# A change to a kernel

A Trainium2 kernel in raw Bass. Each change is traced through the code before it is run; then its result is given, and at the end why.

## The inputs

From the reference program:

~~~python
D_MODEL = 1024
BATCH = 1
SEQ = 512
DEPTH = 2
DEC_BATCH = 1
DEC_SEQ = 64
PAST_LEN = 512
CHUNK = 64
NORM_EPS = 1e-6
GLA_HEADS = 4
GLA_DV = D_MODEL // 2 // GLA_HEADS
GLA_DK = GLA_DV // 2
GLA_K = GLA_HEADS * GLA_DK
GLA_V = GLA_HEADS * GLA_DV
GLA_LR = 16
GLA_GATE_NORMALIZER = 16.0
RWKV_N = 64
RWKV_C = D_MODEL // 2
RWKV_HEADS = RWKV_C // RWKV_N
RWKV_W_LR = 64
RWKV_A_LR = 64
RWKV_G_LR = 128
RWKV_GN_EPS = 64e-5
GLA_COLS = 2 * GLA_K + 2 * GLA_V + GLA_LR
RWKV_COLS = 3 * RWKV_C + RWKV_W_LR + RWKV_A_LR + RWKV_G_LR
IN_COLS = GLA_COLS + RWKV_COLS
MIX_WIDTH = GLA_V + RWKV_C
D_FF = 2816
CONV_W = 3
kernel_name = 'hymba_gla_rwkv7_convffn_stream_step'
_drawn_inputs = setup_inputs
def setup_inputs(seed: int = 0) -> dict:
    key = jax.random.key(seed)
    ks = jax.random.split(key, 30)
    f32 = jnp.float32
    def nrm(k, shape, s):
        return jax.random.normal(k, shape, f32) * s
    return {
        'x_prompt': nrm(ks[0], (BATCH, SEQ, D_MODEL), 1.0),
        'x_sample': nrm(ks[1], (DEC_BATCH, DEC_SEQ, D_MODEL), 1.0),
        'state_gla': nrm(ks[2], (DEPTH, DEC_BATCH, GLA_HEADS, GLA_DK, GLA_DV), 0.1),
        'state_rwkv': nrm(ks[3], (DEPTH, DEC_BATCH, RWKV_HEADS, RWKV_N, RWKV_N), 0.1),
        'state_rwkv_shift': nrm(ks[4], (DEPTH, DEC_BATCH, RWKV_COLS), 1.0),
        'cache_ffn_conv': nrm(ks[5], (DEPTH, DEC_BATCH, CONV_W - 1, D_FF), 1.0),
        'norm_mix': 1.0 + nrm(ks[6], (DEPTH, D_MODEL), 0.02),
        'w_in': nrm(ks[7], (DEPTH, D_MODEL, IN_COLS), D_MODEL ** -0.5),
        'gla_gate_w2': nrm(ks[8], (DEPTH, GLA_LR, GLA_K), GLA_LR ** -0.5),
        'gla_gate_b': nrm(ks[9], (DEPTH, GLA_K), 0.1),
        'gla_norm_w': 1.0 + nrm(ks[10], (DEPTH, GLA_DV), 0.02),
        'rwkv_mu': jax.random.uniform(ks[11], (DEPTH, RWKV_COLS), f32),
        'rwkv_w0': nrm(ks[12], (DEPTH, RWKV_C), 0.5),
        'rwkv_w2': nrm(ks[13], (DEPTH, RWKV_W_LR, RWKV_C), 0.1),
        'rwkv_a0': nrm(ks[14], (DEPTH, RWKV_C), 0.1),
        'rwkv_a2': nrm(ks[15], (DEPTH, RWKV_A_LR, RWKV_C), 0.1),
        'rwkv_g2': nrm(ks[16], (DEPTH, RWKV_G_LR, RWKV_C), RWKV_G_LR ** -0.5),
        'rwkv_k_k': 0.85 + nrm(ks[17], (DEPTH, RWKV_C), 0.05),
        'rwkv_k_a': 1.0 + nrm(ks[18], (DEPTH, RWKV_C), 0.05),
        'rwkv_r_k': nrm(ks[19], (DEPTH, RWKV_HEADS, RWKV_N), 0.1),
        'rwkv_ln_w': 1.0 + nrm(ks[20], (DEPTH, RWKV_C), 0.02),
        'rwkv_ln_b': nrm(ks[21], (DEPTH, RWKV_C), 0.01),
        'w_out': nrm(ks[22], (DEPTH, MIX_WIDTH, D_MODEL), MIX_WIDTH ** -0.5),
        'norm_ffn': 1.0 + nrm(ks[23], (DEPTH, D_MODEL), 0.02),
        'ffn_w_up': nrm(ks[24], (DEPTH, D_MODEL, 2 * D_FF), D_MODEL ** -0.5),
        'ffn_conv_w': nrm(ks[25], (DEPTH, CONV_W, D_FF), CONV_W ** -0.5),
        'ffn_conv_b': nrm(ks[26], (DEPTH, D_FF), 0.01),
        'ffn_w_down': nrm(ks[27], (DEPTH, D_FF, D_MODEL), D_FF ** -0.5),
        'norm_final': 1.0 + nrm(ks[28], (D_MODEL,), 0.02),
    }
def setup_inputs(seed=0):
    import zlib
    import numpy as np
    out = dict(_drawn_inputs(seed))
    spreads = {}
    factors = {'gla_norm_w': 4.079,
     'rwkv_k_k': 14.052,
     'rwkv_ln_w': 5.299,
     'rwkv_ln_b': 21.455,
     'ffn_conv_b': 6.909,
     'norm_final': 7.498}
    for name, (base, spread) in spreads.items():
        noise = np.random.default_rng([zlib.crc32(name.encode()), seed]).standard_normal(out[name].shape)
        drawn = base * np.exp(spread * noise) if base else spread * noise
        out[name] = __import__('jax').numpy.asarray(drawn.astype(out[name].dtype))
    for name, factor in factors.items():
        out[name] = (out[name] * factor).astype(out[name].dtype)
    return out
~~~

## The kernel

This version passes the check below. Parts that the changes do not touch are left out, as marked.

~~~python
from contextlib import ExitStack
import concourse.bass as bass
from concourse import mybir
F32 = mybir.dt.float32
F32R = mybir.dt.float32r
BF16 = mybir.dt.bfloat16
ALU = mybir.AluOpType
ACT = mybir.ActivationFunctionType
P = 128
D = 1024
SEQ = 512
DEC = 64
DEPTH = 2
TOK = SEQ + DEC
C = 64
HT = TOK // 2
NCH = TOK // C
# ... lines 18 to 22 left out
NP = RC // P
GLA_COLS = 2 * GK + 2 * GV + 16
RWKV_COLS = 3 * RC + 256
RT = RWKV_COLS // P
# ... lines 27 to 66 left out
PRE_DV = ["zc", "zg", "lr", "kk0", "kk1", "cum0", "kk2", "cum1", "kk3", "cum2", "cum3", "nl0", "nm0", "nl1", "nm1", "mx0",
          "nl2", "nm2", "mx1", "ka0", "k0", "nl3", "nm3", "mx2", "ka1", "k1", "mx3", "ka2", "k2", "ka3", "k3", "z0", "az0", "z1", "az1",
          "nk0", "b0", "rk0", "bt0", "kt0", "at0", "rt0", "pl0", "nk1", "b1", "rk1", "bt1", "kt1",
          "at1", "rt1", "pl1", "nk2", "b2", "cg0", "cg1", "sc0", "sc1", "rk2", "bv0", "bt2", "kt2",
          "at2", "rt2", "pl2", "nk3", "bv1", "b3", "rk3", "bt3", "kt3", "at3", "rt3", "pl3",
          "qe0", "ke0", "el0", "bv2", "qe1", "ke1", "el1", "bv3"]
F_DV = ["pad", "l0", "l1", "c1", "c2", "h0", "h1", "hl"]
# ... lines 74 to 80 stand in the diff
PE_B = ["Zc", "Z", "Yc", "Z1", "Z2", "U", "S"]
AC_B = ["Zc", "Yc", "Z1", "U"]
DV_B = ["Z", "W", "Sa", "St"]
DV_A = ["Y"]
PE_G = ["scores", "tok", "out", "state"]
AC_G = ["tok", "oE", "oO"]
# ... lines 87 to 93 left out
O_AT = {0: 0, 2: 1, 4: 2, 6: 3, 7: 4}
Y_AT = {2: 0, 4: 1, 6: 2, 7: 3}
N_Y = len(Y_AT)
STATS = ["o0", "m0", "o1", "v0", "m1", "o2", "v1", "m2", "o3", "v2", "v3"]
LAST = NCH - 1
# ... lines 99 to 101 left out
def program(nc, x_prompt, x_sample, state_gla, state_rwkv, state_rwkv_shift, cache_ffn_conv,
# ... lines 103 to 106 left out
    with ExitStack() as ctx:
        def sb(name, shape, dt=F32, scope=ctx):
            return scope.enter_context(nc.sbuf_tensor(name, shape, dt))
        def sem(name):
            return ctx.enter_context(nc.semaphore(name))
# ... lines 112 to 154 left out
        staged = flat[:, 0:3 * NP * C].rearrange("p (a h t) -> p a h t", a=3, h=NP)
# ... lines 156 to 172 left out
        tok = [cut([P, 2, 3, 2, C]) for _ in range(2)]
        DET = [cut([P, 2, 2, 3, C]) for _ in range(2)]
# ... lines 175 to 205 left out
        RW = sb("RW", [P, RT + 2 * NP, TOK])
        R, KK, KA = RW[:, 0:RT], RW[:, RT:RT + NP], RW[:, RT + NP:RT + 2 * NP]
# ... lines 208 to 213 left out
        PS = [ctx.enter_context(nc.psum_tensor(f"ps{i}", [P, 1024], F32)) for i in range(4)]
        def bank(b):
            return PS[b // 2][:, 512 * (b % 2):512 * (b % 2) + 512]
        gr = [bank(0), bank(1)]
        tk = [bank(2), bank(3)]
# ... lines 219 to 229 left out
        def pair3(ap, n=C):
            return ap.rearrange("p (a b) -> p a b", b=n)
# ... lines 232 to 259 left out
        n_hi = sem("n_hi")
        n_lo = sem("n_lo")
        r_scaled, r_own, r_pad, r_out = sem("r_scaled"), sem("r_own"), sem("r_pad"), sem("r_out")
        silu_done = sem("silu_done")
        pre_pe = sem("pre_pe")
        pre_act = sem("pre_act")
# ... lines 266 to 272 stand in the diff
        pe_e, ac_e, dv_e, o_last = sem("pe_e"), sem("ac_e"), sem("dv_e"), sem("o_last")
        po_b = sem("po_b")
        po_s = sem("po_s")
        ac_r, dv_r = sem("ac_r"), sem("dv_r")
        pe_o, ac_o, dv_o, po_o = sem("pe_o"), sem("ac_o"), sem("dv_o"), sem("po_o")
        mo_hi, mo_lo, my_hi, my_lo = sem("mo_hi"), sem("mo_lo"), sem("my_hi"), sem("my_lo")
# ... lines 279 to 287 left out
        def pre(order, l, name):
            return l * len(order) + order.index(name) + 1
        def nth(order, n, name):
            return n * len(order) + order.index(name) + 1
# ... lines 292 to 299 left out
        def _(sp):
            def load(s, k, dst, src):
                sp.wait_ge(w_lo[s], k)
                sp.dma_start(dst, src).then_inc(w_loaded[s], 16)
# ... lines 304 to 306 left out
            def x_block(b):
                t0, w = BLOCKS[b]
                src = x_sample[0] if b == 0 else x_prompt[0, t0 - DEC:t0 - DEC + w, :]
                sp.dma_start(xin[0:w, b, :], src).then_inc(x_loaded[b], 16)
# ... lines 311 to 316 left out
            for l in range(0, DEPTH):
                def rows(name, src):
                    t, o, n = (rows_a, *ROWS_A[name]) if name in ROWS_A else (rows_b, *ROWS_B[name])
                    sp.dma_start(t[o:o + n, :], src).then_inc(rows_loaded, 16)
# ... lines 321 to 404 left out
        def _(po):
            e = nc.gpsimd
            n = 0
            def const(ins):
# ... lines 409 to 411 left out
                po.wait_ge(consts, n)
# ... lines 413 to 447 left out
            def split(s, k, width):
                po.wait_ge(w_hi[s], k + 1)
                e.tensor_tensor(wlo[s][:, 0:width], raw[s][:, 0:width], whi[s][:, 0:width].bitcast(F32),
                                ALU.subtract).then_inc(w_lo[s], 1)
            def spare_split(k):
                po.wait_ge(w_hi[0], k + 1)
# ... lines 454 to 457 left out
            po.wait_ge(w_lo[0], 1)
# ... lines 459 to 461 left out
            for l in range(0, DEPTH):
                def bonus_rest(p):
                    po.wait_ge(pre_act, pre(PRE_AC, l, f"bi{p}"))
# ... lines 465 to 467 left out
                for it in range(1 if l == 0 else 0, RT // 2):
                    for s in range(2):
                        split(s, turn(s, l, PAIRS["rwkv"] + it), KT * P)
                for it in range(0, GT // 2):
                    for s in range(2):
# ... lines 473 to 478 stand in the diff
                    n = l * NCH + j
                    for X, N in ((0, "A"), (1, "B")):
                        po.wait_ge(dv_f, nth(DV_F, n, "E"))
                        e.tensor_tensor(DET[1][:, X, :, 1, :], DET[0][:, X, :, 0, :],
                                        ident2[:, :].unsqueeze(1).broadcast_to([P, 2, C]), ALU.add).then_inc(po_f, 1)
                def group(g):
                    c0, w = GROUPS[g][0] * C, GROUPS[g][1] * C
                    return l * len(GROUPS) + g, slice(c0, c0 + w)
                def finish_o(g):
                    m, cc = group(g)
                    po.wait_ge(silu_done, (l + 1) * NP)
                    po.wait_ge(dv_o, l * len(GROUPS) + g + 1)
                    e.tensor_tensor(G[:, 4:8, cc], G[:, 4:8, cc], G[:, 8:12, cc], ALU.mult).then_inc(po_o, 1)
                def finish_y(g):
                    m, cc = l * N_Y + g, group(g)[1]
                    po.wait_ge(pre_act, pre(PRE_AC, l, "g3"))
                    po.wait_ge(dv_y, nth(DV_Y, m, "yn3"))
# ... lines 496 to 511 stand in the diff
                        stage(i + 2)
                    if i >= 1 and i % 2 == 1:
                        finish_o(i // 2)
                        if i >= 3:
                            finish_y(i // 2 - 1)
# ... lines 517 to 529 left out
        def _(pe):
# ... lines 531 to 555 left out
            def dense(s, k, hi, lo, kts, ready=None, first=0, step=1, spare=False):
                pe.wait_ge(w_lo[s], k + 1)
                pe.wait_ge(psum_free[s], k)
                for kt in range(kts):
                    if ready is not None:
                        pe.wait_ge(ready, first + step * (kt + 1))
# ... lines 562 to 590 left out
            for l in range(0, DEPTH):
# ... lines 592 to 601 left out
                def act(name):
                    pe.wait_ge(pre_act, pre(PRE_AC, l, name))
                def dve(name):
                    pe.wait_ge(pre_dve, pre(PRE_DV, l, name))
# ... lines 606 to 677 left out
                HEADS = (slice(0, C), slice(C, 2 * C))
                def all_four(X):
                    for hp in range(2):
                        for q in range(2):
                            yield hp, q, 2 * X + q, HEADS[hp], HEADS[q]
                def front(sem_, order, j, name):
                    pe.wait_ge(sem_, nth(order, l * NCH + j, name))
                back = glas = front
                def gram(j):
                    cc = bass.ds(j * C, C)
                    if j > 0:
                        front(dv_f, DV_F, j - 1, "L5B")
                    if j > 0 and j != 2:
                        back(ac_b, AC_B, j - 1, "Zc")
                    for X in range(2):
                        for b in range(2):
                            at = (2 * X + b) * P
                            for hp, q, p, own, tok_half in all_four(X):
                                src = R[own, 4 + p, cc] if b else KA[own, p, cc]
                                e.matmul(gr[hp][tok_half, at:at + P], src, RW[own, p:p + RT + 1:RT, cc], start=True, stop=True)
                        for hp, q, p, own, tok_half in all_four(X):
                            mm = e.matmul(tk[hp][tok_half, 384 + X * C:384 + (X + 1) * C], KK[own, p, cc], KA[own, p, cc],
                                          start=True, stop=True)
                    mm.then_inc(pe_f, 1)
                def tokens(j):
                    front(po_s, PO_S, j, "kv")
                    front(dv_f, DV_F, j, "D")
                    for a in range(3):
                        for X in range(2):
                            mm = e.transpose(tk[X][:, a * P:(a + 1) * P],
                                             staged[:, a, 2 * X:2 * X + 2, :].rearrange("p q t -> p (q t)"), ident[:, :])
# ... lines 709 to 735 stand in the diff
                        for X in range(2):
                            n = 2 * hp + X
                            yield n, hp, X, out[:, n * C:(n + 1) * C]
                def carried(i):
                    cc = bass.ds(i * C, C)
                    front(ac_f, AC_F, i, "L4B")
# ... lines 742 to 745 left out
                    for X in range(2):
                        for hp, q, p, own, tok_half in all_four(X):
                            mm = e.matmul(gr[hp][tok_half, X * C:(X + 1) * C], KK[own, p, cc], St[own, p, :],
                                          start=True, stop=True)
                    mm.then_inc(pe_b, 1)
                def carried_y(i):
                    cc = bass.ds(i * C, C)
                    glas(dv_g, DV_G, i, "Sa")
                    if i > 0:
                        back(dv_a, DV_A, i - 1, "Y")
                    for p in range(NP):
                        for h in HEADS:
# ... lines 758 to 764 stand in the diff
                        back(dv_a, DV_A, i - 1, "Y")
                    for n, hp, X, o in solved(zb):
                        for h in HEADS:
                            mm = e.matmul(o[h], EK[i % 2][h, hp, X, 1, C:2 * C], tok[i % 2][h, X, 2, hp, :],
                                          start=True, stop=True)
                    mm.then_inc(pe_b, 2 if i == 1 else 1)
                def solve_z1(i):
                    back(dv_b, DV_B, i, "Z")
                    front(dv_f, DV_F, i, "L5B")
                    for n, hp, X, o in solved(zb[:, 256:512]):
                        for h in HEADS:
                            mm = e.matmul(o[h], Tf[i % 2][h, n, :], Z[h, n, :], start=True, stop=True)
                    mm.then_inc(pe_b, 2 if i == 1 else 1)
                def solve_z2(i):
                    back(ac_b, AC_B, i, "Z1")
                    for n, hp, X, o in solved(zb):
                        for h in HEADS:
                            mm = e.matmul(o[h], EK[i % 2][h, hp, X, 0, C:2 * C], Z1[h, n, :], start=True, stop=True)
                    mm.then_inc(pe_b, 1)
                def solve_u(i):
                    back(dv_b, DV_B, i, "W")
                    for n, hp, X, o in solved(zb[:, 256:512]):
                        for h in HEADS:
# ... lines 788 to 895 left out
                def chunk_mean(i, out, src):
                    return e.matmul(pair3(out), mean64[:, :], src, start=True, stop=True).then_inc(pe_e, 1)
# ... lines 898 to 902 left out
                for i in range(-1, LAST):
                    j = i + 1
                    po_, py = O_AT.get(i), Y_AT.get(i)
# ... lines 906 to 1003 left out
                for h in range(HALVES):
                    for it in range(0, FT):
                        for s in range(2):
                            first = h == 0 and it == 0 and s == 0
# ... lines 1008 to 1012 left out
                    for it in range(0, KT // 2):
                        for s in range(2):
                            first = it == 0 and s == 0
# ... lines 1016 to 1043 left out
        def _(ac):
# ... lines 1045 to 1067 left out
            def added(l, pair, c, width, after, rows=False, ready=False):
                for k in range(KT):
# ... lines 1070 to 1075 left out
                    if c is not None:
# ... lines 1077 to 1079 left out
                        else:
                            square(c, k)
                            e.activation(xg[:, k, :], x[:, k, :], ACT.Copy, scale=gain(c, k)).then_inc(n_t, 1)
# ... lines 1083 to 1086 left out
                    if rows and k == 2:
                        ac.wait_ge(rows_turned, l + 1)
                        ac.wait_ge(stored, l * 64)
                        e.activation(rowout[0:2 * RT, 0, :], PS[3][0:2 * RT, 0:P], ACT.Copy).then_inc(rows_copied, 1)
# ... lines 1091 to 1115 left out
            e.activation(nrs[:, :], PS[2][:, 0:TOK], ACT.Copy).then_inc(n_rs, 2)
            for l in range(0, DEPTH):
                def pe_(name):
                    ac.wait_ge(pre_pe, pre(PRE_PE, l, name))
                def dve(name):
                    ac.wait_ge(pre_dve, pre(PRE_DV, l, name))
                def mine(name):
                    ac.wait_ge(pre_act, pre(PRE_AC, l, name))
                def cells(ap):
                    return ap.rearrange("p (c t) -> p c t", t=CP)[:, :, 1:CP]
                def decays(p):
                    if p == 0:
                        dve("cum3")
                    e.activation(pair3(T[p][:, 0:TOK]), cells(cum[:, p, :]), ACT.Exp, scale=KAPPA).then_inc(pre_act, 1)
                    mine(f"pi{p}")
                    e.activation(cum[:, p, :], cum[:, p, :], ACT.Exp, scale=-KAPPA).then_inc(pre_act, 1)
                def round_rows(p, ready, name, free):
# ... lines 1133 to 1138 left out
                    for b, part in enumerate("hi"):
                        e.activation(rest_hi[b], G[:, 8 + p, b * HT:(b + 1) * HT], ACT.Copy).then_inc(pre_act, 1)
# ... lines 1141 to 1144 left out
                for t in range(0, RT):
# ... lines 1146 to 1153 left out
                    e.activation(T[2 + s][:, 0:TOK], T[s][:, 1:1 + TOK], ACT.Copy, scale=one_mu[:, j:j + 1]).then_inc(r_own, 1)
                    e.activation(last_rows[:, :, j:j + 1], T[s][:, 64:TOK + 1:SEQ].unsqueeze(2), ACT.Copy).then_inc(r_own, 1)
# ... lines 1156 to 1161 left out
                    if 3 <= t < 7:
# ... lines 1163 to 1169 left out
                        e.activation(KA[:, p, :], PS[3][:, 0:TOK], ACT.Sigmoid, bias=pcol("a0", p)).then_inc(pre_act, 1)
# ... lines 1171 to 1188 left out
                def copy_gate(p):
                    dve(f"pl{p}")
                    pe_(f"g{p}")
                    e.activation(gate[:, p, :], PS[3][:, 0:TOK], ACT.Copy).then_inc(pre_act, 1)
# ... lines 1193 to 1195 left out
                for t in range(0, GT):
# ... lines 1197 to 1212 left out
                    if t in (4, 5):
                        q = t - 4
                        dve(f"sc{q}")
                        e.activation(pair3(Ei[:, q, :]), cells(cg[:, q, :]), ACT.Exp, scale=-1.0 / 16).then_inc(pre_act, 1)
# ... lines 1217 to 1226 left out
                    if t == 10:
                        bonus_bias(2)
                bonus_bias(3)
                copy_gate(3)
                def step(sem_, order, j, name):
                    ac.wait_ge(sem_, nth(order, l * NCH + j, name))
# ... lines 1233 to 1246 stand in the diff
                        e.activation(Zc.rearrange("p (h x) t -> p h (x t)", h=2),
                                     PS[0].rearrange("p (h n) -> p h n", h=2)[:, :, 0:2 * C], ACT.Copy).then_inc(ac_b, 1)
                def copy_carried_y(i):
                    if i != 1:
                        step(pe_b, PE_B, i, "Yc")
                        e.activation(Yc[:, :, :], pair3(gb[:, 0:4 * C]), ACT.Copy).then_inc(ac_b, 1)
                def copy_back(i, name, dst, src):
                    step(pe_b, PE_B, i, name)
                    e.activation(dst, pair3(src), ACT.Copy).then_inc(ac_b, 3 if i == 1 and name == "Z1" else 1)
                def group(g):
                    c0, w = GROUPS[g][0] * C, GROUPS[g][1] * C
                    return l * len(GROUPS) + g, slice(c0, c0 + w), w
                def square_o(g):
# ... lines 1260 to 1262 left out
                    for q in ("oE", "oO"):
                        ac.wait_ge(ac_g, nth(AC_G, l * NCH + sum(GROUPS[g]) - 1, q))
# ... lines 1265 to 1282 left out
                def round_stat(name):
# ... lines 1284 to 1289 left out
                    if kind == "m":
                        ac.wait_ge(dv_a, nth(DV_A, l * NCH + sum(GROUPS[g]) - 1, "Y"))
# ... lines 1292 to 1295 left out
                    for b in range(2):
                        src = R[:, 2 * b:2 * b + 2, cc] if kind == "m" else \
                            pair3(SQ[:, int(kind == "o"), b * 2 * w:(b + 1) * 2 * w], w)
                        e.activation(pair3(rest_hi[b][:, 0:2 * w], w), src, ACT.Copy).then_inc(ac_r, 1)
# ... lines 1300 to 1315 left out
                def mixed_o(g):
# ... lines 1317 to 1321 left out
                    e.activation(mh[:, 0:4, cc], G[:, 4:8, cc], ACT.Copy).then_inc(mo_hi, 1)
                def mixed_y(g):
# ... lines 1324 to 1328 left out
                    e.activation(mh[:, 4:8, cc], R[:, 0:4, cc], ACT.Copy).then_inc(my_hi, 1)
                def square_chunk(name, src, dst):
                    ac.wait_ge(dv_e, nth(DV_E, l, "c" + name))
                    e.activation(dst, src, ACT.Square).then_inc(ac_e, 1)
                def log_chunk(name, src, dst):
                    ac.wait_ge(pe_e, nth(PE_E, l, "v" + name))
                    e.activation(dst, pair3(src), ACT.Ln, bias=scal[:, 2:3]).then_inc(ac_e, 1)
                for i in range(-1, LAST):
                    j = i + 1
                    po_, py = O_AT.get(i), Y_AT.get(i)
                    if i >= 0:
                        copy_carried(i)
                        copy_carried_y(i)
                        if po_ is not None and j < LAST:
                            square_o(po_)
                        copy_back(i, "Z1", Z1[:, :, :], zb[:, 256:512])
                        if po_ is not None and j < LAST:
                            round_stat(f"o{po_}")
                    if i >= 1 and i % 2 == 1:
                        rstd_o(i // 2)
                        if i >= 3:
                            rstd_y(i // 2 - 1)
                    if i >= 2 and i % 2 == 0:
# ... lines 1352 to 1358 stand in the diff
                        copy_back(i, "U", U[:, :, :], zb[:, 256:512])
                    if i + 1 in Y_AT and i + 1 < LAST - 1:
                        round_stat(f"m{Y_AT[i + 1]}")
                    if py is not None and i < LAST - 1:
                        square_y(py)
                    if po_ is not None and i < LAST - 1:
# ... lines 1365 to 1370 stand in the diff
                        round_stat(f"v{py}")
                    step(pe_g, PE_G, j, "tok")
# ... lines 1373 to 1378 stand in the diff
                    elif py is not None:
                        log_y(py)
                    step(pe_g, PE_G, j, "out")
                    for hp in range(2):
                        e.activation(G[:, 4 + hp:7 + hp:2, bass.ds(j * C, C)], pair3((zb, gb)[hp][:, 0:2 * C]), ACT.Copy)\
                         .then_inc(ac_g, 1)
# ... lines 1385 to 1388 left out
                    if i == LAST - 1:
                        log_y(py)
                seventh, eighth = slice((LAST - 1) * C, LAST * C), slice(LAST * C, TOK)
# ... lines 1392 to 1412 left out
                def widen_tile(h, it, next_width):
                    t = (l * HALVES + h) * FT + it
                    f = h * FT + it
                    first = h == 0 and it == 0
# ... lines 1417 to 1427 left out
                    e.activation(HH(it), hf[:, :], ACT.Copy).then_inc(f_hi, 1)
# ... lines 1429 to 1449 left out
        def _(dv):
# ... lines 1451 to 1474 left out
            for l in range(0, DEPTH):
# ... lines 1476 to 1482 left out
                def pe_(name):
                    dv.wait_ge(pre_pe, pre(PRE_PE, l, name))
                def act(name):
                    dv.wait_ge(pre_act, pre(PRE_AC, l, name))
                def mine(name):
                    dv.wait_ge(pre_dve, pre(PRE_DV, l, name))
                e.memset(cum[:, :, :].rearrange("p a (c t) -> p a c t", t=CP)[:, :, :, 0], 0.0).then_inc(pre_dve, 1)
                e.memset(cg[:, :, :].rearrange("p a (c t) -> p a c t", t=CP)[:, :, :, 0], 0.0).then_inc(pre_dve, 1)
# ... lines 1491 to 1496 left out
                def low_rank():
                    pe_("lr")
                    e.tensor_tensor(by_half(G[:, 7, :]), acc(PS[2]), by_half(nrs[:, :]), ALU.mult).then_inc(pre_dve, 1)
# ... lines 1500 to 1519 left out
                def key(p):
                    row_of(4 + p)
                    e.tensor_scalar(KK[:, p, :], R[:, 4 + p, :], pcol("k_k", p), None, ALU.mult).then_inc(pre_dve, 1)
                def decay_sum(p):
                    act(f"w{p}")
                    mine("zc")
                    e.tensor_tensor_scan(cum[:, p, :], restart[:, :], cum[:, p, :], 0.0, ALU.mult, ALU.add)\
                     .then_inc(pre_dve, 1)
                def key_norm(p):
                    pe_(f"n{p}")
                    e.tensor_scalar(by_half(G[:, 8 + p, :]), acc(PS[2 + p % 2]), 1e-24 / 64, None, ALU.max)\
                     .then_inc(pre_dve, 1)
                def key_rest(p):
                    act(f"ni{p}")
                    for b in range(2):
                        e.tensor_tensor(rest_lo[b], G[:, 8 + p, b * HT:(b + 1) * HT], rest_hi[b].bitcast(F32),
                                        ALU.subtract).then_inc(pre_dve, 1)
# ... lines 1537 to 1543 left out
                def nk(p):
                    act(f"kn{p}")
                    e.scalar_tensor_tensor(out=KK[:, p, :], in0=KK[:, p, :], scalar=1.0, in1=G[:, 8 + p, :],
                                           op0=ALU.mult, op1=ALU.mult).then_inc(pre_dve, 1)
                def b_vector(p):
                    mine(f"nk{p}")
                    e.scalar_tensor_tensor(out=KA[:, p, :], in0=KK[:, p, :], scalar=1.0, in1=KA[:, p, :],
                                           op0=ALU.mult, op1=ALU.mult).then_inc(pre_dve, 1)
                def rk(p):
                    row_of(p)
                    mine(f"b{p}")
                    e.scalar_tensor_tensor(out=G[:, 8 + p, :], in0=R[:, p, :], scalar=r_k64[:, p:p + 1], in1=R[:, 4 + p, :],
                                           op0=ALU.mult, op1=ALU.mult).then_inc(pre_dve, 1)
                def b_tilde(p):
                    act(f"pi{p}")
                    mine(f"b{p}")
                    e.scalar_tensor_tensor(out=KA[:, p, :], in0=KA[:, p, :], scalar=1.0, in1=T[p][:, 0:TOK],
                                           op0=ALU.mult, op1=ALU.mult).then_inc(pre_dve, 1)
                def k_tilde(p):
                    mine(f"rk{p}")
                    e.scalar_tensor_tensor(out=R[:, 4 + p, :], in0=R[:, 4 + p, :], scalar=1.0, in1=T[p][:, 0:TOK],
                                           op0=ALU.mult, op1=ALU.mult).then_inc(pre_dve, 1)
                def a_tilde(p):
                    act(f"pp{p}")
                    v = cum[:, p, :].rearrange("p (c t) -> p c t", t=CP)
                    e.scalar_tensor_tensor(out=pair3(KK[:, p, :]), in0=pair3(KK[:, p, :]), scalar=-1.0,
                                           in1=v[:, :, 0:C], op0=ALU.mult, op1=ALU.mult).then_inc(pre_dve, 1)
                def r_tilde(p):
                    e.scalar_tensor_tensor(out=pair3(R[:, p, :]), in0=pair3(R[:, p, :]), scalar=1.0, in1=cells(cum[:, p, :]),
                                           op0=ALU.mult, op1=ALU.mult).then_inc(pre_dve, 1)
                def last_decays(p):
                    e.tensor_copy(Plast[:, p, :], cum[:, p, C::CP]).then_inc(pre_dve, 1)
                def logits(q):
                    z, az = G[:, 4 + 2 * q, :], G[:, 5 + 2 * q, :]
                    pe_(f"l{q}")
                    e.tensor_scalar(z, PS[2 + q][:, 0:TOK], pcol("gate_b", q), None, ALU.add).then_inc(pre_dve, 1)
                    mine(f"z{q}")
                    e.scalar_tensor_tensor(out=az, in0=z, scalar=-1.0, in1=z, op0=ALU.mult, op1=ALU.max)\
                     .then_inc(pre_dve, 1)
                def gate_sums():
                    for q in range(2):
                        act(f"lz{q}")
                        e.scalar_tensor_tensor(out=cells(cg[:, q, :]), in0=pair3(G[:, 4 + 2 * q, :]), scalar=0.0,
                                               in1=pair3(G[:, 5 + 2 * q, :]), op0=ALU.min, op1=ALU.subtract)\
                         .then_inc(pre_dve, 1)
                    for q in range(2):
                        mine(f"cg{q}")
                        e.tensor_tensor_scan(cg[:, q, :], restart[:, :], cg[:, q, :], 0.0, ALU.mult, ALU.add)\
                         .then_inc(pre_dve, 1)
                def bonus(p):
                    pe_(f"b{p}")
                    mine(f"kt{p}")
                    e.tensor_tensor(by_half(T[p][:, 0:TOK]), acc(PS[2]), by_half(R[:, 8 + p, :]), ALU.mult)\
                     .then_inc(pre_dve, 1)
                def gla_scaled(q):
# ... lines 1599 to 1601 left out
                    e.scalar_tensor_tensor(out=pair3(G[:, q, :]), in0=pair3(G[:, q, :]), scalar=0.125, in1=cells(cg[:, q, :]),
                                           op0=ALU.mult, op1=ALU.mult).then_inc(pre_dve, 1)
                    e.scalar_tensor_tensor(out=G[:, 2 + q, :], in0=G[:, 2 + q, :], scalar=1.0, in1=Ei[:, q, :],
                                           op0=ALU.mult, op1=ALU.mult).then_inc(pre_dve, 1)
                    e.tensor_copy(EgL[:, q, :], cg[:, q, C::CP]).then_inc(pre_dve, 1)
# ... lines 1607 to 1686 left out
                def step(sem_, order, j, name):
                    dv.wait_ge(sem_, nth(order, l * NCH + j, name))
                def mask_inverse(j):
                    step(pe_f, PE_F, j, "gram")
                    det = DET[0].rearrange("p h x c t -> p (h x) c t")
                    e.tensor_tensor(det[:, :, 0, :], PS[0].rearrange("p (a b t) -> p a b t", a=4, b=2)[:, :, 0, C:2 * C],
                                    m_be[:, :].unsqueeze(1).broadcast_to([P, NP, C]), ALU.mult).then_inc(dv_f, 1)
                    e.tensor_tensor(DET[0][:, :, :, 2, :],
                                    PS[1].rearrange("p (h n) -> p h n", h=2)[:, :, 6 * C:8 * C]
                                    .rearrange("p h (x t) -> p h x t", x=2),
                                    m_bd[:, :].unsqueeze(1).unsqueeze(1).broadcast_to([P, 2, 2, C]), ALU.mult).then_inc(dv_f, 1)
                def mask_gram(j, hp):
                    e.tensor_tensor(EK[j % 2][:, hp].rearrange("p x b t -> p x (b t)"), gr[hp].rearrange("p (x n) -> p x n", x=2),
                                    m_gram[:, :, :].rearrange("p b t -> p (b t)").unsqueeze(1).broadcast_to([P, 2, 2 * P]),
                                    ALU.mult).then_inc(dv_f, 1)
                def add_power(j, X, k):
                    N = "AB"[X]
                    step(pe_f, PE_F, j, f"L{k}{N}")
                    if k == 2:
# ... lines 1706 to 1712 stand in the diff
                    step(pe_b, PE_B, i, "Z")
                    if i == 1:
                        e.tensor_copy(Z[:, :, :], pair3(zb[:, 0:256])).then_inc(dv_b, 1)
                    else:
                        step(ac_b, AC_B, i, "Zc")
                        e.tensor_tensor(Z[:, :, :], Zc[:, :, :], pair3(zb[:, 0:256]), ALU.add).then_inc(dv_b, 1)
                def add_y(i):
                    y = by_pair(R[:, 0:4, bass.ds(i * C, C)])
                    step(pe_b, PE_B, i, "S")
                    if i == 1:
                        e.tensor_copy(y, from_rows(0)).then_inc(dv_a, 1)
                    else:
                        step(ac_b, AC_B, i, "Yc")
                        e.tensor_tensor(y, by_pair(Yc), from_rows(0), ALU.add).then_inc(dv_a, 1)
                def add_rest(i):
                    step(pe_b, PE_B, i, "Z2")
                    step(dv_b, DV_B, i, "Z")
                    e.tensor_tensor(W[:, :, :], Z[:, :, :], pair3(zb[:, 0:256]), ALU.add).then_inc(dv_b, 1)
                def new_state(i):
                    decay = Plast[:, :, i:i + 1].broadcast_to([P, NP, C])
                    step(pe_b, PE_B, i, "S")
# ... lines 1734 to 1747 left out
                def new_gla_state(j):
                    step(pe_g, PE_G, j, "state")
                    decay = EgL[:, :, j:j + 1].broadcast_to([P, 2, GDV])
                    if j == 1:
                        e.tensor_tensor(Sg[:, :, :], pair3(gb[:, 0:256], GDV), decay, ALU.mult).then_inc(dv_g, 2)
                    else:
                        if j > 0:
                            step(dv_g, DV_G, j - 1, "Sg")
                        e.tensor_tensor(Sg[:, :, :], Sg[:, :, :], pair3(gb[:, 0:256], GDV), ALU.add).then_inc(dv_g, 1)
# ... lines 1757 to 1769 left out
                def stat_rest(name):
# ... lines 1771 to 1773 left out
                    for b in range(2):
                        src = R[:, 2 * b:2 * b + 2, cc] if kind == "m" else \
# ... lines 1776 to 1778 left out
                def scale_o(g):
                    m, cc, w = group(g)
                    dv.wait_ge(ac_o, nth(AC_O, m, "oex"))
                    e.scalar_tensor_tensor(out=G[:, 4:8, cc], in0=G[:, 4:8, cc], scalar=pcol("gla_w"),
                                           in1=pair3(SQ[:, 1, 0:NP * w], w), op0=ALU.mult, op1=ALU.mult).then_inc(dv_o, 1)
# ... lines 1784 to 1798 left out
                def keep_states(c, src):
                    dv.wait_ge(st_pe, l * 3 + c)
                    e.tensor_copy(StT, pair3(src[:, 0:NP * C])).then_inc(kept, 1)
# ... lines 1802 to 1807 left out
                for i in range(-1, LAST):
                    j = i + 1
                    po_, py = O_AT.get(i), Y_AT.get(i)
# ... lines 1811 to 1848 left out
                    if i == -1:
                        dv.wait_ge(st_pe, l * 3 + 1)
                        e.tensor_copy(St[:, :, :], pair3(pb[:, 0:NP * C])).then_inc(st_dve, 1)
# ... lines 1852 to 1978 left out
~~~

## The check

Each version is built for the chip and then run in the instruction-level simulator with its race detector on. The run must end, and the outputs must be finite and agree with the reference within bounds. A version can fail by a data race, a semaphore race, a deadlock, NaN or inf, wrong values, a read of memory that it has not written, or a refusal by the build. The simulator fills memory that was never written with NaN and refuses most reads of bytes that still belong to an earlier tile.

## Change 1, to the kernel above

~~~diff
--- before.py
+++ after.py
@@ -74,7 +74,8 @@
 def turn(s, l, pair):
     return l * PAIRS_OF_LAYER + pair
 PE_F = ["gram", "tok", "L1A", "L1B", "L2A", "L2B", "L3A", "L3B", "L4A", "L4B", "L5A", "L5B"]
-AC_F = ["tok", "L1A", "L1B", "L2A", "L2B", "L3A", "L3B", "L4A", "L4B"]
+AC_F = ["L1A", "L1B", "L2A", "L2B", "L3A", "L3B", "L4A", "L4B"]
+AC_T = ["tok"]
 DV_F = ["E", "D", "MA", "MB", "L2A", "L2B", "L3A", "L3B", "L4A", "L4B", "L5A", "L5B"]
 PO_F = ["TA", "TB"]
 PO_S = ["bv", "kv"]
@@ -266,7 +267,7 @@
         pre_dve = sem("pre_dve")
         st_pe = sem("st_pe")
         st_dve = sem("st_dve")
-        pe_f, ac_f, dv_f, po_f = sem("pe_f"), sem("ac_f"), sem("dv_f"), sem("po_f")
+        pe_f, ac_f, ac_t, dv_f, po_f = sem("pe_f"), sem("ac_f"), sem("ac_t"), sem("dv_f"), sem("po_f")
         pe_b, ac_b, dv_b, dv_a = sem("pe_b"), sem("ac_b"), sem("dv_b"), sem("dv_a")
         pe_g, ac_g, dv_g = sem("pe_g"), sem("ac_g"), sem("dv_g")
         pe_y, ac_y, dv_c, dv_y, po_y = sem("pe_y"), sem("ac_y"), sem("dv_c"), sem("dv_y"), sem("po_y")
@@ -473,6 +474,16 @@
                         split(s, turn(s, l, PAIRS["gla"] + it), KT * P)
                         if 2 * it + s in (3, 5, 8, 11):
                             bonus_rest((3, 5, 8, 11).index(2 * it + s))
+                def stage(j):
+                    cc = slice(j * C, (j + 1) * C)
+                    if j == 0:
+                        for name in ("kt3", "bt3", "ke1"):
+                            po.wait_ge(pre_dve, pre(PRE_DV, l, name))
+                    else:
+                        po.wait_ge(pe_f, nth(PE_F, l * NCH + j - 1, "tok"))
+                    e.tensor_copy(staged[:, 0], KA[:, :, cc]).then_inc(po_s, 1)
+                    e.tensor_copy(staged[:, 1:3].rearrange("p a h t -> p (a h) t"), R[:, 4:12, cc]).then_inc(po_s, 1)
+                stage(0)
                 for s in range(2):
                     split(s, turn(s, l, PAIRS["out"]), KT * P)
                 def start_inverse(j):
@@ -496,16 +507,6 @@
                     e.tensor_tensor(R[:, 0:4, cc], R[:, 0:4, cc], BV[:, :, cc], ALU.add).then_inc(po_y, 1)
                     po.wait_ge(po_y, nth(PO_Y, l * (N_Y - 1) + g, "yb"))
                     e.tensor_tensor(R[:, 0:4, cc], R[:, 0:4, cc], gate[:, :, cc], ALU.mult).then_inc(po_y, 1)
-                def stage(j):
-                    cc = slice(j * C, (j + 1) * C)
-                    if j == 0:
-                        for name in ("kt3", "bt3", "ke1"):
-                            po.wait_ge(pre_dve, pre(PRE_DV, l, name))
-                    else:
-                        po.wait_ge(pe_f, nth(PE_F, l * NCH + j - 1, "tok"))
-                    e.tensor_copy(staged[:, 0], KA[:, :, cc]).then_inc(po_s, 1)
-                    e.tensor_copy(staged[:, 1:3].rearrange("p a h t -> p (a h) t"), R[:, 4:12, cc]).then_inc(po_s, 1)
-                stage(0)
                 for i in range(-1, LAST):
                     start_inverse(i + 1)
                     if i < LAST - 1:
@@ -709,27 +710,25 @@
                     mm.then_inc(pe_f, 1)
                 def level(j, hp, k):
                     N, d = "AB"[hp], DET[(k + 1) % 2]
-                    powers = gr[hp][:, 0:4 * C].rearrange("p (x c t) -> p x c t", x=2, c=2)
-                    product = pair3(tk[hp][:, 0:2 * C])
+                    out = gr[hp][:, 0:6 * C].rearrange("p (x c t) -> p x c t", x=2, c=3)
                     if k == 1:
                         front(dv_f, DV_F, j, "M" + N)
                     else:
                         front(ac_f, AC_F, j, f"L{k - 1}{N}")
                         if k == 2:
                             front(po_f, PO_F, j, "T" + N)
-                            front(ac_f, AC_F, j, "tok")
                         else:
+                            if k == 5:
+                                front(ac_t, AC_T, j, "tok")
                             front(dv_f, DV_F, j, f"L{k - 1}{N}")
                     for X in range(2):
-                        for h in HEADS:
-                            if k < 4:
-                                mm = e.matmul(powers[h, X, 0], d[h, hp, X, 2], d[h, hp, X, 0], start=True, stop=True)
+                        first, last = int(k > 3), 1 if k == 1 else 2
                         for h in HEADS:
                             if k < 5:
-                                mm = e.matmul(powers[h, X, 1], d[h, hp, X, 0], d[h, hp, X, 2], start=True, stop=True)
+                                mm = e.matmul(out[h, X, 2], d[h, hp, X, 0], d[h, hp, X, 2], start=True, stop=True)
                         for h in HEADS:
-                            if k > 1:
-                                mm = e.matmul(product[h, X], d[h, hp, X, 2], d[h, hp, X, 1], start=True, stop=True)
+                            to = out[h, X, first:last] if k < 5 else pair3(tk[hp][:, 0:2 * C])[h, X]
+                            mm = e.matmul(to, d[h, hp, X, 2], d[h, hp, X, first:last], start=True, stop=True)
                     mm.then_inc(pe_f, 1)
                 def solved(out):
                     for hp in range(2):
@@ -758,7 +757,7 @@
                             mm = e.matmul(gb[h, p * C:(p + 1) * C], St[h, p, :], R[h, p, cc], start=True, stop=True)
                     mm.then_inc(pe_b, 1)
                 def solve_z(i):
-                    front(ac_f, AC_F, i, "tok")
+                    front(ac_t, AC_T, i, "tok")
                     front(dv_f, DV_F, i, "MB")
                     glas(ac_g, AC_G, i, "oE")
                     if i > 0:
@@ -1233,14 +1232,14 @@
                 def copy_tokens(j):
                     step(pe_f, PE_F, j, "tok")
                     e.activation(tok[j % 2].rearrange("p x a h t -> p x (a h t)"),
-                                 PS[1].rearrange("p (x n) -> p x n", x=2)[:, :, 0:6 * C], ACT.Copy).then_inc(ac_f, 1)
+                                 PS[1].rearrange("p (x n) -> p x n", x=2)[:, :, 0:6 * C], ACT.Copy).then_inc(ac_t, 1)
                 def copy_powers(j, hp, k):
                     step(pe_f, PE_F, j, f"L{k}" + "AB"[hp])
-                    src = gr[hp][:, 0:4 * C].rearrange("p (x c t) -> p x c t", x=2, c=2)
+                    src = gr[hp][:, 0:6 * C].rearrange("p (x c t) -> p x c t", x=2, c=3)
                     if k < 4:
-                        e.activation(DET[k % 2][:, hp, :, 0:3:2, :], src, ACT.Copy).then_inc(ac_f, 1)
-                    else:
-                        e.activation(DET[k % 2][:, hp, :, 2, :], src[:, :, 1, :], ACT.Copy).then_inc(ac_f, 1)
+                        e.activation(DET[k % 2][:, hp, :, 0:3:2, :], src[:, :, 0:3:2, :], ACT.Copy).then_inc(ac_f, 1)
+                    else:
+                        e.activation(DET[k % 2][:, hp, :, 2, :], src[:, :, 2, :], ACT.Copy).then_inc(ac_f, 1)
                 def copy_carried(i):
                     if i != 1:
                         step(pe_b, PE_B, i, "Zc")
@@ -1352,7 +1351,6 @@
                         mixed_o(i // 2 - 1)
                         if i >= 4:
                             mixed_y(i // 2 - 2)
-                    copy_tokens(j)
                     copy_powers(j, 0, 1)
                     copy_powers(j, 1, 1)
                     if i >= 0:
@@ -1365,6 +1363,8 @@
                         log_o(po_)
                     copy_powers(j, 0, 2)
                     copy_powers(j, 1, 2)
+                    if py is None:
+                        copy_tokens(j)
                     if i == LAST - 1:
                         square_y(py)
                     if py is not None:
@@ -1373,6 +1373,8 @@
                     e.activation(gtok[:, :], gb[:, 0:6 * C], ACT.Copy).then_inc(ac_g, 1)
                     copy_powers(j, 0, 3)
                     copy_powers(j, 1, 3)
+                    if py is not None:
+                        copy_tokens(j)
                     if i == LAST - 1:
                         mixed_o(i // 2)
                         mixed_y(i // 2 - 1)
@@ -1706,7 +1708,10 @@
                         step(po_f, PO_F, j, "T" + N)
                     else:
                         step(dv_f, DV_F, j, f"L{k - 1}{N}")
-                    src = pair3(tk[X][:, 0:2 * C])
+                    if k < 5:
+                        step(ac_f, AC_F, j, f"L{k}{N}")
+                    src = gr[X][:, 0:6 * C].rearrange("p (x c t) -> p x c t", x=2, c=3)[:, :, 1, :] if k < 5 else \
+                        pair3(tk[X][:, 0:2 * C])
                     dst = DET[k % 2][:, X, :, 1, :] if k < 5 else Tf[j % 2][:, 2 * X:2 * X + 2, :]
                     e.tensor_tensor(dst, DET[(k + 1) % 2][:, X, :, 1, :], src, ALU.add).then_inc(dv_f, 1)
                 def add_z(i):
~~~

### Trace

1. Hunks in order.
- `AC_F` loses "tok" (9 names become 8) and `AC_T = ["tok"]` appears.
- A semaphore `ac_t` is created.
- On Pool, `stage` and `stage(0)` move ahead of the "out" splits; `staged`, `po_s`.
- `level` writes `gr[hp]` columns 0:384 as [x=2, c=3, 64] for k<5 and `tk[hp]` columns 0:128 for k=5; the "tok" wait moves from k=2 to k=5.
- `solve_z` waits on `ac_t`.
- `copy_tokens` increments `ac_t`; `copy_powers` reads c=0,2 of three.
- `copy_tokens(j)` moves after the level-2 copies, or after the level-3 copies when `py` is set.
- `add_power` waits on `ac_f` for k<5 and reads `gr[X]`.

2. Counts. `ac_f` gets one increment from each printed `copy_powers`: A then B for k=1, 2, 3. The k=4 calls are not printed. For l=0, j=0, L1A is 1 and L4B is 8; j=1 starts at 9, so `nth` matches the 8-name list. `ac_t` gets one per chunk: j=0 waits for 1, j=8 of layer 1 for 18. Printed waits for "tok" on ACT use `AC_T`. No printed `AC_F` "tok" remains.

3. PSUM layout. `gr = [bank(0), bank(1)]` and `tk = [bank(2), bank(3)]`. The new view takes 384 of 512 fp32 columns, inside one bank. X=0 uses 0:192 and X=1 uses 192:384. At k=2 the matmul writes `out[h, X, 0:2]`, 128 columns, from `d[h, hp, X, 0:2]`; slot 2 is written separately. Each has `start=True, stop=True`, so clearing the bits of the other groups costs nothing: nothing accumulates.

4. Values. k=1, d=DET[0]: `first, last = 0, 1`, so slot 0 takes d2ᵀd0 and slot 2 takes d0ᵀd2. The old k=1 formed the same two and no product. k=2 and k=3 form slots 0, 1, 2. k=4 has first=1, last=2: product and slot 2. k=5 forms the product alone in `tk`. Old behaviour per k: power 0 for k<4, power 1 for k<5, product for k>1. These agree. At k=5 the output is [64,64] and the moving operand [64,1,64]; `gram` likewise pairs a flat [64,128] output with a [64,2,64] operand, and the element counts are equal.

5. Are all moving bytes written at k=2? DET[1] slots 0 and 2 come from `copy_powers(j, hp, 1)` (waited as L1N); slot 1 comes from Pool's `DET[1][:, X, :, 1, :]` (waited as `po_f` T). At k=3, slot 1 of DET[0] comes from `add_power` k=2, waited through `dv_f` L2. No unwritten operand.

6. Does L1 overwrite a Gram matrix still being read? `front(dv_f, DV_F, j, "M" + N)` waits for `mask_gram` on that bank, and E precedes MA on the Vector queue. L1A in bank 0 may overlap MB in bank 1, which is another bank.

7. Collisions in `gr` between ACT and Vector are the new danger, since the PSUM page of the Trainium skill makes any two engines in one bank and quadrant an error, reads included. `add_power` adds `step(ac_f, AC_F, j, f"L{k}{N}")` before its read, so ACT's copy of that bank is complete. ACT may then be on the other bank. PE's next write to it, level k+1, waits for both `ac_f` L{k}N and `dv_f` L{k}N.

8. Who writes `gr` after level 4? `carried(i)` puts columns 0:128 there and visibly waits for `ac_f` L4B. Vector now reads `gr` at level 4 after that same count, so this wait alone would leave the read of `add_power(i, X, 4)` against PE's write. The other guard is `level(i, 1, 5)`, which waits `dv_f` L4B; if it stands before `carried(i)` on PE, the in-order queue covers the write. Lines 742-745 and 906 onward, with the waits and the calling order, are left out. The printed ACT loop has `copy_carried(i)` at the start of iteration i, while chunk i's levels belong to iteration i-1, which fits level 5 coming first. Open but leaning closed.

9. `gram(j)` writes all of `gr` and `tk` 384:512. It waits for `dv_f` L5B of j-1, which follows Vector's L4 reads; level 5 in turn waited for `ac_t` tok, so `copy_tokens(j-1)` has left banks 2 and 3 before the next Gram or `tokens`.

10. Late `copy_tokens`: tokens remain in `tk` 0:384 until read. Levels 1 to 4 no longer touch `tk`; L5 waits for `AC_T`. L5A writes bank 2, then L5B bank 3 while Vector may read bank 2: disjoint banks. `solve_z(i)`, reading `tok[i % 2]`, waits for `ac_t`. At i=-1, `py` is None and the copy follows L2; at i=2, `py`=0 and it follows L3; at i=7, `py`=3, likewise after L3. Each trip runs exactly one, before the `log_y(py)` printed after the left-out lines 1385-1388. Where the level-4 copies stand is not printed, yet level 4 does not wait for tok, so no circle arises there.

11. DET reuse. Copy k=2 overwrites DET[0] slots 0 and 2; Pool's read of slot 0 ended before level 2 through T. Copy k=3 overwrites DET[1] after pe_f L3, and PE starts and completes matmuls in program order, so level 2's reads are over. E of j+1 follows Gram j+1, hence L5B.

12. Could Vector's new wait on ACT close a circle? Before copying L2, ACT does `copy_back(i, "U", ...)`, which needs PE's U and so Vector's W. It also does `square_y` and `log_o`, which can depend on Vector statistics. If Vector placed those after `add_power(j, 0, 2)`, it would hang. Lines 1811-1848 hold that order and are left out; nothing printed shows the bad order. `round_stat("m..")` needs a Y of an earlier group, so it gives no visible circle.

13. Pool's move. `stage(0)` waits for kt3, bt3 and ke1 as before, and now runs before the "out" splits. Those waits come from pre-phase vector work, not from the output weights. R rows 4:12 and KA are final by the named waits as far as printed (rows 8:12 are only read by `bonus`). `staged` is a view of `flat`, whose owner is left out. Did the "out" splits' `w_hi` wait protect it by implying the last GLA products were done? The preceding `bonus_rest(3)` waits for `bi3`, which ACT issues inside its GT loop, before the last rows, so part of that order survives. The later `stage(j)` still waits for the previous tokens.

14. Operands: `add_power` has one PSUM input and one SBUF input, shapes [128,2,64] throughout; the strided ACT source `0:3:2` matches its destination.

15. Weighing: no printed line fails. The riskiest new access is Vector's level-4 read of `gr` against `carried`, closed by level 5's `front(dv_f, DV_F, j, f"L{k - 1}{N}")` if that call comes first, as seems likely. After it stands a hang through the hidden Vector order. The forecast is a pass, with a data race as the main alternative.

Verdict before the run: it passes the check (chance of passing: 66 in 100).

### Result

The version passed the check. It also gave the right result on a Trainium2 chip.

## Why change 1 passed

A near version failed with a data race:

~~~text
PsumBankConflict: PSUM bank conflict (core 0): DVE READ(ps0) and the earlier Activation READ(ps0) both use PSUM bank 0, partitions 0-31, and nothing orders them: the earlier instruction is Activation instruction #145 and engine DVE is only synchronized with Activation instructions through #143.
Prior Instruction I-16619 : ACT Activation wait:S[pe_f]>=5 out=[dt.float32@work_set+3584:[[9216, 128], [192, 2], [128, 2], [1, 64]]] in=[dt.float32@ps0_set:[[1024, 128], [192, 2], [128, 2], [1, 64]], 0, 1, 0] func=ActivationFunctionType.Copy  update:S[ac_f]++1
[cut]
~~~

From that version to this one (the hunks that bear on the fault; 8 others are left out):

~~~diff
--- before.py
+++ after.py
@@ -1702,5 +1709,8 @@
                     else:
                         step(dv_f, DV_F, j, f"L{k - 1}{N}")
-                    src = gr[X][:, 0:6 * C].rearrange("p (x c t) -> p x c t", x=2, c=3)[:, :, 1, :]
+                    if k < 5:
+                        step(ac_f, AC_F, j, f"L{k}{N}")
+                    src = gr[X][:, 0:6 * C].rearrange("p (x c t) -> p x c t", x=2, c=3)[:, :, 1, :] if k < 5 else \
+                        pair3(tk[X][:, 0:2 * C])
                     dst = DET[k % 2][:, X, :, 1, :] if k < 5 else Tf[j % 2][:, 2 * X:2 * X + 2, :]
                     e.tensor_tensor(dst, DET[(k + 1) % 2][:, X, :, 1, :], src, ALU.add).then_inc(dv_f, 1)
~~~

The rule comes from the message and the PSUM page of the Trainium skill: ScalarE and VectorE may not be in one bank and quadrant at once, reads included, even at disjoint columns.

The change puts the level product in slot 1 of `gr[hp]`, between the powers in slots 0 and 2. `copy_powers` and `add_power` now read the same bank after the same `pe_f` count. In the kernel before, the product was in `tk[hp]`, another bank, which kept them apart.

The line that holds is `step(ac_f, AC_F, j, f"L{k}{N}")`, under `if k < 5`. At k=5 the product goes to `tk`, and `copy_powers` does not read it.

The near version lacked that step. Its Activation instruction I-16619 waits `pe_f` >= 5, which is L2A of chunk 0 in layer 0, and reads strides 192 and 128, slots 0 and 2: `copy_powers(0, 0, 2)`. The Vector reader is not quoted; likely `add_power(0, 0, 2)`, which waited only on PE and Pool. Being synchronized through #143, with #145 unordered, fits PE's L2A having waited for the L1A copy only. Its level 5 also read `gr`; no run isolates that.

No chip run of the near version is shown; the skill page measures this read pair as a collision.

The trace in hindsight. Step 7 decided it: it named the two readers of one bank and the added `ac_f` wait.

Step 7 is loose at one point: "PE's next write to it, level k+1" is untrue for k=4, since level 5 writes `tk`. Step 8 takes up that case.

Steps 8 and 12 rested on left-out lines (the order of `level` 5 before `carried`, and Vector's order in the chunk loop), step 13 partly on unseen ones, and step 12's "Y of an earlier group" on the unprinted `GROUPS`. The pass settles in the simulator that no race and no circle arises there. The counts 9 and 18 in step 2 recount correctly.

To carry over. When a change puts results read by ScalarE and by VectorE into one PSUM bank, check that one reader waits for the other, not only for the matmul, even where their columns are disjoint.
